# Two-layer conditioned trunk: convolution and pooling mixers with gated feed-forward layers

A Trainium2 kernel in Tile, and a series of changes to it. Each change is traced through the code, then its result is given.

The kernel carries 1024 positions in two chunks of 512 (A and B) through two layers, one with a 31-tap convolution mixer and one with a pooling mixer, each followed by a gated feed-forward of 22 blocks. Each call of `products` is three F32R matmuls on a high and a low part, accumulated mostly in the 6 PSUM banks of tag "mm"; convolution taps that `PE_TAPS` does not give to the tensor engine accumulate in 2 banks of tag "ca" on the Vector engine, or in SBUF windows on GpSimd. Work for the tensor engine is queued with `unit` and emitted by `run_units`, which loads weights ahead into 5 slots; between products `pace()` steps tasks for norms, taps and conditioning according to a clock model. Gated blocks that do not stay on chip are spilled to the DRAM tiles `gd` and fetched again for the down products. Tile derives semaphores and slot releases from the accesses, and `tc.add_manual_dep` adds further ordering edges.

## The inputs

The reference program's inputs, by name, type and shape:

~~~text
x: float32 [1, 1024, 1024]
c: float32 [1, 1024]
ada_w: float32 [2, 1024, 6144]
ada_b: float32 [2, 6144]
norm_mix_g: float32 [2, 1024]
norm_ffn_g: float32 [2, 1024]
conv_w1: float32 [1, 1024, 2048]
conv_b1: float32 [1, 2048]
conv_wdw: float32 [1, 31, 1024]
conv_bdw: float32 [1, 1024]
conv_ln_g: float32 [1, 1024]
conv_ln_b: float32 [1, 1024]
conv_w2: float32 [1, 1024, 1024]
conv_b2: float32 [1, 1024]
pool_w: float32 [1, 4, 256, 256]
pool_ls: float32 [1, 1024]
ffn_w_gate: float32 [2, 1024, 2816]
ffn_w_up: float32 [2, 1024, 2816]
ffn_w_down: float32 [2, 2816, 1024]
final_g: float32 [1024]
~~~

## The kernel

This version passes the check below. Parts that the changes do not touch are left out, as marked.

~~~python
import math
from contextlib import ExitStack, contextmanager
import concourse.bass as bass
import concourse.tile as tile
from concourse import mybir
from concourse.masks import make_identity
from concourse._compat import with_exitstack
F32 = mybir.dt.float32
F32R = mybir.dt.float32r
I32 = mybir.dt.int32
AF = mybir.ActivationFunctionType
ALU = mybir.AluOpType
MUL, ADD, SUB = ALU.mult, ALU.add, ALU.subtract
P = 128
D = 1024
S = 1024
KT = D // P
F = 2816
NF = F // P
DEPTH = 2
CW = 31
HALO = CW - 1
WINDOWS = (2, 4, 8, 16)
PHALO = max(WINDOWS) - 1
WSLOT = 544
EPS = 1e-6
CHUNKS = ((0, 512), (512, 512))
CENTRED = (0, 2, 3, 1, 5, 6, 4, 7)
ENDS = ((0, 256), (256, 256))
NP = NF // 2
GROUP = 4
ROUND = 4
HEADS = (9, 8)
ROUNDS = (2, 1)
W_BUFS = 5
RAW_BUFS = 3
ADA_BUFS = 2
BANKS = 6
HOLD = 1
FIRST = 4
SHARE = 1
HOLD_LN = 3
PE_TAPS = {6: 15, 7: CW}
DIAGS = 8
LOAD = {"load": 4.0, "slow": 6.0, "next": 4.0, "dots": 4.0}
ON_DVE = (1, 4)
AHEAD = 4
RECENT = 6
ENDING = 3
BESIDE = 12
HOLD_TAPS = 4
STRETCH = 1.2
LATER = 300
DELAY = {"stats": 2.75, "spread": 3.0, "soon": 0.5, "settled": 3.0, "later": 5.0, "root": 3.4}
DELAY_BEHIND = {"stats": 8, "spread": 4, "soon": 0.5, "settled": 3.0, "later": 8}
_COLS = {}
_n = 0
for _name, _w in (
# ... lines 59 to 64 left out
NVEC = _n
# ... lines 66 to 70 left out
PRICES = {
# ... lines 72 to 79 left out
class Engine:
    def __init__(self, eng, key, clock, prices, order):
        self.eng, self.key, self.clock, self.prices, self.order = eng, key, clock, prices, order
        self.spent = 0.0
# ... lines 84 to 97 left out
def trunk(ctx, tc, xT, c, vec, ada, adan, w1f, w1, wdg, w2, wgu, wdn, wpl, out):
# ... lines 99 to 101 left out
    V_ = Engine(nc.vector, "V", clock, PRICES["V"], lambda i: order(i))
    G_ = Engine(nc.gpsimd, "G", clock, PRICES["G"], lambda i: order(i))
    S_ = Engine(nc.scalar, "S", clock, PRICES["S"], lambda i: order(i))
# ... lines 105 to 108 left out
    def matmul(out, lhsT, rhs, start, stop, more=False):
        n = out.shape[-1]
        clock["PE"] += n / 2400 * (1 if rhs.dtype == F32R else 4) + 0.0025
        last_mm[0] = nc.tensor.matmul(out, lhsT, rhs, start=start, stop=stop, skip_group_check=more).ins.name
    def order(ins):
        if behind[0] and last_mm[0] is not None:
            tc.add_manual_dep(ins.ins, last_mm[0], edge, reason="behind the products")
        return ins
    class Dma:
        def dma_start(self, *a):
            return order(nc.sync.dma_start(*a))
# ... lines 120 to 126 left out
    def load_next(dst, src):
        d = nc.sync.dma_start(dst, src)
        if last_load[0] is not None:
            tc.add_manual_dep(d.ins, last_load[0], edge, reason="loads in order")
        last_load[0] = d.ins.name
    calm = [False]
    def either(n):
        if calm[0]:
            return V_
        now = clock["PE"]
        v, g = (max(clock[e], now) + engines[e].price("tensor_tensor", n) for e in "VG")
        return V_ if v <= g else G_
    cst = ctx.enter_context(tc.tile_pool(name="cst", bufs=1))
    slots = ctx.enter_context(tc.tile_pool(name="slots", bufs=KT))
    wts = ctx.enter_context(tc.tile_pool(name="wts", bufs=W_BUFS))
    raws = ctx.enter_context(tc.tile_pool(name="raws", bufs=RAW_BUFS))
    tmp = ctx.enter_context(tc.tile_pool(name="tmp", bufs=2))
    ps = ctx.enter_context(tc.tile_pool(name="ps", bufs=BANKS, space=bass.MemoryType.PSUM))
    dram = ctx.enter_context(tc.tile_pool(name="dram", bufs=1, space=bass.MemoryType.DRAM))
    uid = [0]
    def nm(s):
        uid[0] += 1
        return f"{s}_{uid[0]}"
    tasks = []
    lax = [False]
    stretch = [1.0]
    forced = [False]
    quiet, recent, beside, lows = [False], [], [], {}
    def step(t, e):
        behind[0] = not t.urgent
        before = {k: engines[k].spent for k in "VG"}
        with tc.high_priority(offset=0 if t.urgent else -LATER):
            moved = t.step(e)
        behind[0] = False
        if V_.spent > before["V"] and getattr(t, "dots", False):
            recent.append(V_.last.ins)
            del recent[:-RECENT]
        if V_.spent > before["V"] and isinstance(t, Taps) and t.ch.i:
            beside.append(V_.last.ins)
            del beside[:-BESIDE]
        for k in "VG":
            clock[k] += (stretch[0] - 1) * (engines[k].spent - before[k])
        return moved
    def pace(ahead=AHEAD):
        for t in [t for t in tasks if t.urgent or getattr(t, "free", False)]:
            while step(t, "V"):
                pass
        moved = True
        while moved and tasks:
# ... lines 176 to 179 left out
    def finish(*these):
        forced[0] = True
        for t in these:
            while not t.done:
                e = "V" if clock["V"] <= clock["G"] else "G"
                o = "VG"[e == "V"]
                if not any(step(q, e) for q in [t] + tasks) and not any(step(q, o) for q in [t] + tasks):
                    raise RuntimeError("nothing moves")
                clock["PE"] = max(clock["PE"], min(clock["V"], clock["G"]))
        forced[0] = False
    class Task:
        def __init__(self, gen, urgent=False, at=None):
            self.gen, self.done, self.urgent, self.until, self.mark = gen, False, urgent, 0.0, None
            tasks.insert(0 if urgent else len(tasks) if at is None else at, self)
        def step(self, e):
            if e != "V" or self.done or clock["PE"] < self.until and not forced[0]:
                return False
            try:
                if self.mark is None:
                    self.mark = clock["PE"] - V_.spent
                said = next(self.gen)
                if said == "wait":
                    return False
                if said in LOAD:
                    self.until = clock["PE"] + LOAD[said]
                elif said == "root":
                    self.until, self.mark = clock["PE"] + DELAY[said], None
                elif said is not None:
                    self.until = (self.mark + V_.spent if self.urgent else max(clock["V"], clock["S"])) + (DELAY if self.urgent or not lax[0] else DELAY_BEHIND)[said]
                    self.mark = None
            except StopIteration:
                self.done = True
                tasks.remove(self)
            return True
    chunks = A, B = [Chunk(0), Chunk(1)]
    TMPW = max(n for _, n in CHUNKS)
    def block(tag, name, dt=F32R):
        pool, bufs = (raws, RAW_BUFS if tag == "raw" else ADA_BUFS) if tag in ("raw", "ada") else (slots, KT if tag[0] == "h" else KT // 2)
        return pool.tile([P, 2, 512], dt, tag=tag, name=nm(name), bufs=bufs)
    def pair(tag, name):
        t = block(tag, name)
        return t[:, 0], t[:, 1]
    def wpair(ch, name, dt=F32):
        return slots.tile([P, 2, WSLOT], dt, tag=f"u{ch.i}", name=nm(name), bufs=KT // 2)
    def wslot(ch, name, p):
        if st.get((name, "pair", ch.i), (None,))[0] != p // 2:
            st[name, "pair", ch.i] = p // 2, wpair(ch, name)
        return st[name, "pair", ch.i][1][:, p % 2, : ch.width]
    def bank(name):
        return ps.tile([P, 512], F32, tag="mm", name=nm(name))
    def spare_bank(name):
        return ps.tile([P, 512], F32, tag="ca", name=nm(name), bufs=2)
    alt = [0]
    def output(name, spread):
        if spread:
            alt[0] += 1
# ... lines 236 to 238 left out
    def temp(n, name="t", bufs=0):
        t = tmp.tile([P, TMPW], F32, tag=name if bufs else "t", name=nm(name), bufs=bufs or 4)
        return t[:, :n]
    def window(n, name):
        t = tmp.tile([P, PHALO + TMPW], F32, tag="win", name=nm(name), bufs=3)
        return t[:, :n]
    cact = cst.tile([P, D], F32, name="cact")
    vecs = cst.tile([P, NVEC], F32, name="vecs")
    xp = [[block(f"x{ch.i}", "x", F32) for k in range(KT // 2)] for ch in chunks]
    x = [[pairs[k // 2][:, k % 2] for k in range(KT)] for pairs in xp]
    xd = [dram.tile([KT // 2, P, 2, 512], F32, name=f"xd_{i}") for i in range(2)]
    gd = [[[dram.tile([P, 2, 512], F32, name=f"gd_{l}_{i}_{f}") for f in range(NF)] for i in range(2)] for l in range(DEPTH)]
    rd = [[dram.tile([P, 2, 512], F32, name=f"rd_{l}_{f}") for f in range(NP)] for l in range(DEPTH)]
    def x_out(ch):
        for m in range(KT // 2):
            sync.dma_start(xd[ch.i][m], xp[ch.i][m])
    def x_in(ch):
        for m in range(KT // 2):
            xp[ch.i][m] = block(f"x{ch.i}", "x", F32)
            sync.dma_start(xp[ch.i][m], xd[ch.i][m])
        x[ch.i][:] = [xp[ch.i][k // 2][:, k % 2] for k in range(KT)]
    for k in range(KT // 2):
        load_next(xp[0][k], xT[0, :, 2 * k : 2 * k + 2])
    crow = raws.tile([P, D], F32, tag="raw", name="crow")[0:1]
    nc.scalar.dma_start(crow, c)
    ones = cst.tile([P, P], F32, name="ones")
    V_.memset(ones, 1.0 / D)
    S_.activation(tmp.tile([P, 16], F32, tag="col0", name="first_act", bufs=1)[:, 0:1], ones[:, 0:1], AF.Silu)
    ident = cst.tile([P, P], F32, name="ident")
    make_identity(nc, ident)
    recip = cst.tile([P, PHALO], F32, name="recip")
    for t in range(PHALO):
        G_.memset(recip[:, t : t + 1], 1.0 / (t + 1))
    ccols = cst.tile([P, KT, 32], F32, name="ccols")
    quarters = cst.tile([P, 4], F32, name="quarters")
# ... lines 274 to 277 left out
    def V(name, j, n=1):
        b = _COLS[name] + j
        return vecs[:, b : b + n]
    mod = cst.tile([P, DEPTH * 6 * KT], F32, name="mod")
    gains = cst.tile([P, 4, DEPTH * KT], F32, name="gains")
    scale_m, scale_f, gate_m, gate_f = (gains[:, i] for i in range(4))
    gate_b = cst.tile([P, KT], F32, name="gate_b")
    uhalo = cst.tile([P, KT, HALO], F32, name="uhalo")
# ... lines 286 to 290 left out
    def ada_load(src, queue=sync):
        w = raws.tile([P, D], F32, tag="ada", name=nm("adaw"), bufs=ADA_BUFS)
        queue.dma_start(w, src)
        return w
    def ada_task(l, js, pause=None, first=None):
        def gen():
            todo = [(j, k) for j in js for k in range(KT)]
            ws = [ada_load(ada[(l * 6 + j) * KT + k], soft) for j, k in todo[:ADA_BUFS]]
            for i, (j, k) in enumerate(todo):
                yield first if first and i == 0 else pause or ("next" if lax[0] else "slow")
                ada_dot(ws.pop(0), l, j, k)
                if i + ADA_BUFS < len(todo):
                    j2, k2 = todo[i + ADA_BUFS]
                    ws.append(ada_load(ada[(l * 6 + j2) * KT + k2], soft))
                if k == KT - 1:
                    ada_post(l, j, 0, KT, G_)
                    ada_done.add((l, j))
        task = Task(gen(), False, 0)
        task.dots = True
        return task
    ada_done = set()
    def ada_post(l, j, k, n, eng):
        b = (l * 6 + j) * KT + k
        m = mod[:, b : b + n]
        eng.tensor_tensor(m, m, V("ada_b", b, n), op=ADD)
        ada_gains(l, j, k, n, eng)
# ... lines 317 to 332 left out
    Q = D // 4
# ... lines 334 to 364 left out
    def shift(l, j, k):
        b = (l * 6 + j) * KT + k
        return mod[:, b : b + 1]
    def load_weight(src, n=D, load=nc.sync.dma_start, summed=False):
        raw = raws.tile([P, D], F32, tag="raw", name=nm("raw"))[:, :n]
        dst = raw if len(src.shape) == 2 else raw.rearrange("p (a b) -> p a b", a=src.shape[1])
        load(dst, src)
        wt = wts.tile([P, 2, D], F32R, tag="w", name=nm("w"))
        S_.copy(wt[:, 0, :n], raw)
        if summed:
            S_.activation(wt[:, 1, :n], raw, AF.Copy, scale=-1.0)
            low = wt[:, 1, :n]
            order(nc.gpsimd.dma_start(low if len(src.shape) == 2 else low.rearrange("p (a b) -> p a b", a=src.shape[1]), src, accum_op=ADD))
            clock["G"] = max(clock["G"], clock["PE"]) + 1.0
            return wt
        (V_ if st.get("own") else either(n)).tensor_tensor(wt[:, 1, :n], raw, wt[:, 0, :n].bitcast(F32), op=SUB)
        if st.get("own"):
            lows[id(wt)] = V_.last.ins, wt
        return wt
    def products(out, wt, k, act, first, last, o=0, n=None, more=False):
        wk = slice(k * P, (k + 1) * P)
        for i, (wp, a) in enumerate(((0, 0), (0, 1), (1, 0))):
            cols = act[a][:, o : o + n] if n else act[a]
            matmul(out, wt[:, wp, wk], cols, start=first and i == 0, stop=last and i == 2, more=more)
    def rsqrt(v, y, t):
        V_.tensor_scalar(y.bitcast(I32), v.bitcast(I32), 1, None, op0=ALU.logical_shift_right)
        V_.tensor_scalar(y.bitcast(I32), y.bitcast(I32), -1, 0x5F3759DF, op0=MUL, op1=ADD)
        yield
        for _ in range(3):
            V_.tensor_tensor(t, v, y, op=MUL)
            yield
            V_.scalar_tensor_tensor(t, t, -0.5, y, op0=MUL, op1=MUL)
            yield
            V_.scalar_tensor_tensor(y, t, 1.5, y, op0=ADD, op1=MUL)
            yield
    def mean_rsqrt(acc, n, keep=False, when="stats", loose=False, early=False):
        count = n // P
        yield when
        b = bank("var")
        for i in range(count):
            matmul(b[:, i : i + 1], acc[:, i * P : (i + 1) * P], ones[:, 0:1], start=True, stop=True)
        v, t = b[:, :count], b[:, 16 : 16 + count]
        V_.tensor_scalar(v, v, EPS, None, op0=ADD)
        col = tmp.tile([P, 16], F32, tag="col1", name=nm("col"), bufs=1)[:, :count]
        for _ in rsqrt(v, col, t):
            if loose:
                yield
        done = V_.last.ins.name
        for ins in [] if loose else recent + (beside if early else []) + [lows[id(wt)][0] for wt in st.get("loaded", [])[1:] if id(wt) in lows]:
            tc.add_manual_dep(ins, done, edge, reason="behind the root")
        recent.clear()
        yield "spread" if loose else "root"
        r = spare_bank("rstd") if "taps_done" in st else bank("rstd")
        for i in range(count):
            matmul(r[:, i * P : (i + 1) * P], col[:, i : i + 1].broadcast_to([P, P]), ident, start=True, stop=True)
        r = r[:, :n]
        if not keep:
            return r
        held = temp(n, "ny", 2)
        S_.copy(held, r)
        return held
    def biased(ch):
        for k in range(KT):
            S_.activation(x[ch.i][k], x[ch.i][k], AF.Identity, bias=gate_b[:, k : k + 1])
    class Squares:
        def __init__(self, ch, psum=False):
            self.ch, self.acc, self.psum, self.waiting = ch, None, psum, []
        def square(self, k):
# ... lines 433 to 435 left out
            else:
                sq = temp(ch.n)
                self.waiting.append(sq)
            S_.activation(sq, x[ch.i][k], AF.Square)
        def sum(self, last):
# ... lines 441 to 444 left out
        def add(self, k):
            self.square(k)
            if k:
                self.sum(k == KT - 1)
    def sum_sq(srcs, n):
        acc = None
        for s in srcs:
            if acc is None:
                acc = temp(n, "acc", 2)
                S_.activation(acc, s, AF.Square)
            else:
                sq = temp(n)
                S_.activation(sq, s, AF.Square)
                V_.tensor_tensor(acc, acc, sq, op=ADD)
            yield
        return acc
    def xsub(ch, k, o, n):
        return x[ch.i][k][:, o : o + n]
    def rms(ch, keep=False):
        acc = yield from sum_sq(x[ch.i], ch.n)
        return (yield from mean_rsqrt(acc, ch.n, keep))
    def now(gen):
        while True:
            try:
                next(gen)
            except StopIteration as e:
                return e.value
    def modulated(ch, l, ffn, h, rstd, k):
        lk = l * KT + k
        t = temp(ch.n)
        sc = (scale_f if ffn else scale_m)[:, lk : lk + 1]
        sh = shift(l, 3 if ffn else 0, k)
        V_.scalar_tensor_tensor(t, x[ch.i][k], sc, rstd, op0=MUL, op1=MUL)
        hi, lo = h[k]
        S_.activation(hi, t, AF.Identity, bias=sh)
        V_.scalar_tensor_tensor(lo, t, sh, hi.bitcast(F32), op0=ADD, op1=SUB)
    def norm(ch, l, ffn, key, keep=False, squares=None):
        blocks = [block(f"h{ch.i}", "h") for _ in range(KT)]
        h = st[key] = [(b[:, 0], b[:, 1]) for b in blocks]
        st["blocks", ch.i] = blocks
        if squares is not None:
            rstd = yield from mean_rsqrt(squares.acc, ch.n, keep, loose=ch.i and not l)
        else:
            rstd = yield from rms(ch, keep)
        quiet[0] = ffn and not l
        for k in range(KT):
            if k == HOLD_TAPS:
                quiet[0] = False
            modulated(ch, l, ffn, h, rstd, k)
            yield
    units = []
    def unit(emit, *weights):
        units.append((weights, emit))
    def direct(src):
        return lambda: load_weight(src)
    def run_units(cap, early):
        queue = [w for ws, _ in units for w in ws]
        loaded = st["loaded"] = list(early)
        del queue[: len(early)]
        used = [0]
        def ahead(free):
            while queue and len(loaded) + used[0] - free < cap:
                src = queue.pop(0)
                loaded.append(src() if callable(src) else load_weight(src, summed=True))
                if len(loaded) > 1:
                    break
        def give():
            used[0] -= 1
            ahead(0)
        for ws, emit in units:
            def take():
                ahead(0)
                used[0] += 1
                return loaded.pop(0)
            if emit.__name__ == "kept":
                emit(take, give)
            else:
                emit(take)
                used[0] -= len(ws)
                ahead(0)
            pace()
# ... lines 526 to 532 left out
    def conv_glu(ch, p, ba, bg):
# ... lines 534 to 536 left out
        if ch.i == 0 and PE_TAPS.get(p) == CW:
# ... lines 538 to 540 left out
            for part in (hi, lo):
                G_.memset(part[:, HALO - 2 : HALO].bitcast(F32), 0.0)
            S_.copy(hi[:, HALO:], ba)
            V_.tensor_tensor(lo[:, HALO:], ba, hi[:, HALO:].bitcast(F32), op=SUB)
            S_.copy(uhalo[:, p, :], ba[:, ch.n - HALO :])
            return
        V_.scalar_tensor_tensor(u[:, HALO:], ba, V("conv_b1", p), sg, op0=ADD, op1=MUL)
        if ch.i == 0:
            V_.scalar_tensor_tensor(uhalo[:, p, :], ba[:, ch.n - HALO :], V("conv_b1", p), sg[:, ch.n - HALO :], op0=ADD, op1=MUL)
    def conv_in(*todo, fine=4):
        def emit(take):
            got = {}
            for each in todo:
                if each is None:
                    finish(T["norm_b"])
                    continue
                ch, p = each
                conv_u(ch, p)
                wts = got.setdefault(p, [])
                b = [bank("a"), bank("g")]
                for i in range(2):
                    if len(wts) == i:
                        wts.append(take())
                    for k in range(KT):
                        products(b[i], wts[i], k, st["h", ch.i][k], k == 0, k == KT - 1)
                        if k % fine == fine - 1:
                            pace()
                conv_glu(ch, p, *b)
                if ch.i == 0 and PE_TAPS.get(p, 0) < CW:
                    T["taps", 0, p] = Taps(A, p)
                if ch.i == 0 and p == KT - 1:
                    for q in PE_TAPS:
                        if PE_TAPS[q] < CW:
                            split_u(q)
        tiles = list(dict.fromkeys(e[1] for e in todo if e))
        unit(emit, *[w1[p, i] for p in tiles for i in range(2)])
# ... lines 577 to 604 left out
    class Taps:
        def __init__(self, ch, p):
            self.ch, self.p, self.done, self.urgent = ch, p, False, False
            self.acc, self.part, self.other = None, None, None
            others = tap_groups(p) if ch.i == 0 and p in PE_TAPS else []
            self.todo, self.awaits = [j for j in range(CW - 1) if not any(j in js for js in others)], bool(others)
            tasks.append(self)
        def step(self, e):
            ch, p = self.ch, self.p
            n = ch.n
            u = st["u", ch.i, p]
            w = lambda j: V("conv_wdw", j * KT + p)
            if self.done or quiet[0]:
                return False
            if self.todo:
                if e == "V" and self.acc is None and sum(isinstance(t, Taps) and t.acc is not None for t in tasks) >= 2:
                    return False
                if e == "G":
                    if self.acc is None and self.part is None and sum(isinstance(t, Taps) and t.part is not None for t in tasks) >= 2:
                        return False
                    if len(self.todo) <= 2:
                        return False
                j = self.todo.pop(0)
                if e == "V":
                    src = u[:, j : j + n]
                    if self.acc is None:
                        self.acc = spare_bank("ca")
                        V_.tensor_scalar(self.acc, src, w(j), V("conv_bdw", p), op0=MUL, op1=ADD)
                    else:
                        V_.scalar_tensor_tensor(self.acc, src, w(j), self.acc, op0=MUL, op1=ADD)
                    twin = [t for t in tasks if isinstance(t, Taps)][:2]
                    if len(twin) == 2 and twin[0] is self:
                        i, k = (tasks.index(t) for t in twin)
                        tasks[i], tasks[k] = tasks[k], tasks[i]
                elif self.part is None:
                    self.part = window(n, "pa")
                    G_.tensor_scalar(self.part, u[:, j : j + n], w(j), 0.0, op0=MUL, op1=ADD)
                else:
                    pr = temp(n, "pr")
                    S_.activation(pr, u[:, j : j + n], AF.Copy, scale=w(j))
                    G_.tensor_tensor(self.part, self.part, pr, op=ADD)
                return True
            if e != "V" or self.awaits and self.other is None:
                return False
            d = u[:, HALO : HALO + n]
            if self.part is not None:
                V_.tensor_tensor(self.acc, self.part, self.acc, op=ADD)
            V_.scalar_tensor_tensor(d, d, w(CW - 1), self.acc, op0=MUL, op1=ADD)
            if self.awaits:
                V_.tensor_tensor(d, d, self.other, op=ADD)
            self.done = True
            tasks.remove(self)
            left = st["taps", ch.i]
            left[p] = True
            return True
# ... lines 660 to 668 left out
    def layer_norm_silu(ch):
# ... lines 670 to 688 left out
        if ch.i == 0:
            yield from centred(vs, b, n)
        else:
            for k in range(KT):
                V_.tensor_tensor(vs[k], vs[k], b, op=SUB)
                yield
        quiet[0] = not ch.i
        acc = yield from sum_sq([vs[k] for k in CENTRED], n)
        quiet[0] = False
        recent.clear()
        if ch.i == 0:
            for ins in beside:
                tc.add_manual_dep(ins, V_.last.ins.name, edge, reason="behind the sums")
            recent.extend(beside[2:])
            beside.clear()
        rstd = yield from mean_rsqrt(acc, n, when="settled" if ch.i else "stats", early=not ch.i)
        S_.activation(tmp.tile([P, 16], F32, tag="col0", name=nm("col"), bufs=1)[:, 0:1], acc[:, 0:1], AF.Silu)
        hv = [pair(f"h{ch.i}", "v") for _ in range(KT)]
        sws = []
        def low(k):
            (V_ if ch.i else (G_, V_)[k % 2]).tensor_tensor(hv[k][1], sws[k], hv[k][0].bitcast(F32), op=SUB)
        for k in range(KT):
            V_.tensor_tensor(vs[k], vs[k], rstd, op=MUL)
            sw = temp(n)
            sws.append(sw)
            S_.activation(sw, vs[k], AF.Silu, bias=V("conv_ln_b", k), scale=V("conv_ln_g", k))
# ... lines 715 to 727 left out
    def conv_out(ch, squares, then=None):
        def done(d, b):
            update(ch, d, b, gate_m, 0)
            squares.add(d)
        def emit_of(ds):
            def emit(take):
                wts = [take() for _ in ds]
                bs = [bank("y") for _ in ds]
                for k in range(KT):
                    for wt, b in zip(wts, bs):
                        products(b, wt, k, st["v", ch.i][k], k == 0, k == KT - 1)
                    if len(ds) > 1:
                        pace()
                for d, b in zip(ds, bs):
                    done(d, b)
            return emit
        for ds in [(0, 1) if ch.i else (0,), *(() if ch.i else ((1,),)), *((d,) for d in range(2, KT))]:
            unit(emit_of(ds), *[direct(w2[d]) if ch.i and d > 1 else w2[d] for d in ds])
            if then is not None and ds[0] == 0:
                unit(then)
    def pool_h(ch, l):
        hp = st["hp", ch.i] = [wslot(ch, "hp", k) for k in range(KT)]
        for k in range(KT):
            if ch.i == 0:
                G_.memset(hp[k][:, :PHALO], 0.0)
            else:
                G_.tensor_copy(hp[k][:, :PHALO], phalo[:, k, :])
        n = ch.n
        rstd = yield from rms(ch, True)
        for k in range(KT):
            lk = l * KT + k
            t = temp(n)
            V_.scalar_tensor_tensor(t, x[ch.i][k], scale_m[:, lk : lk + 1], rstd, op0=MUL, op1=MUL)
            S_.activation(hp[k][:, PHALO : PHALO + n], t, AF.Identity, bias=shift(l, 0, k))
            yield
        if ch.i == 0:
            for k in range(KT):
                G_.tensor_copy(phalo[:, k, :], hp[k][:, ch.n : ch.n + PHALO])
# ... lines 766 to 806 left out
    def split(t, dst, eng=None):
        S_.copy(dst[:, 0], t)
        (eng or either(t.shape[-1])).tensor_tensor(dst[:, 1], t, dst[:, 0].bitcast(F32), op=SUB)
    def quarter(l, fp, i, tag):
        raw = block(tag, "raw", F32).rearrange("p a b -> p (a b)")
        nc.sync.dma_start(raw, wgu[l, fp, i])
        return raw
    def two_banks(name):
        return bank(name), bank(name)
    def gated(l, i, f, g, u, kept=False):
        t = temp(512)
        S_.activation(t, g, AF.Silu)
# ... lines 819 to 823 left out
        else:
            soft.dma_start(gd[l][i][f], both.bitcast(F32))
    def head(l, fp, kept=False):
        bs = []
        def first(take):
            wt, h = take(), st["h", 0]
            bs.extend(two_banks("p"))
# ... lines 831 to 839 left out
            sync.dma_start(rd[l][fp], r)
        def second(take):
            wt, h = take(), st["h", 0]
            for o, b in enumerate(bs):
                for j in range(4):
                    products(b, wt, 4 * o + j, h[4 + j], False, j == 3, more=True)
                pace()
            gated(l, 0, 2 * fp, *bs, kept)
        def way(src, near):
            return direct(src) if near else src
        return (first, way(wgu[l, fp, 0], fp % ROUND < 2)), (second, way(wgu[l, fp, 1], fp % ROUND == 0))
    def in_turn(l, fps, kept=False, behind_it=None):
        for fp in fps:
            first, second = head(l, fp, kept)
            unit(*first)
            if behind_it:
                unit(*behind_it)
            behind_it = second
        if behind_it:
            unit(*behind_it)
    def combined(src, summed=False):
        wt = wts.tile([P, 2, D], F32R, tag="w", name=nm("w"))
        if summed:
            S_.copy(wt[:, 0], src)
            S_.activation(wt[:, 1], src, AF.Copy, scale=-1.0)
            order(nc.gpsimd.dma_start(wt[:, 1], src, accum_op=ADD))
            clock["G"] = max(clock["G"], clock["PE"]) + 0.9
            return wt
        split(src, wt)
        lows[id(wt)] = V_.last.ins, wt
        return wt
    def joint_weights(l, fp):
        w = {}
        def added(i, src):
            order(nc.gpsimd.dma_start(w[i], wgu[l, fp, src], accum_op=ADD))
            clock["G"] = max(clock["G"], clock["PE"]) + 0.9
        def s2():
            for i in (0, 3, 2, 1):
                w[i] = quarter(l, fp, i, "u1")
            added(0, 2)
            added(2, 3)
            w[4] = block("u0", "s2", F32).rearrange("p a b -> p (a b)")
            either(D).tensor_tensor(w[4], w[0], w[3], op=ADD)
            return combined(w[4])
        def s1():
            return combined(w[2], fp == 0)
        def s3():
            return combined(w[0], fp == 0)
        def s4():
            either(D).tensor_tensor(w[1], w[1], w[4], op=ADD)
            return combined(w[1], fp == 0)
        def a22():
            return combined(w[3], fp == 0)
        return s2, s1, s3, s4, a22
    def joint(l, fp):
        c = {}
        def part(name, banks, after, again, before=None):
            def emit(take):
                if before is not None:
                    before()
                if not again:
                    c[banks] = two_banks(banks)
# ... lines 902 to 912 left out
        def load():
            c["r1"] = [tmp.tile([P, TMPW], F32, tag=tag, name=nm("r1"), bufs=2) for tag in ("acc", "ny")]
# ... lines 915 to 949 left out
    def combinations(l, squares):
        hb = st["hb"] = [block("h1", "hb", F32) for _ in range(4)]
        T = st["T"] = {name: {} for name in ("t1", "t2", "n3", "b22", "n4")}
# ... lines 953 to 955 left out
        def then(name, *args, **kw):
            d = getattr(V_, name)(*args, **kw)
            if last[0] is not None:
                tc.add_manual_dep(d.ins, last[0], edge, reason="in this order")
            last[0] = d.ins.name
        def normed(j):
            for k in (4 + j, j):
                t = hb[j][:, k // 4]
                then("scalar_tensor_tensor", t, x[1][k], scale_f[:, lk + k : lk + k + 1], rstd, op0=MUL, op1=MUL)
                S_.activation(t, t, AF.Identity, bias=shift(l, 3, k))
        def sums(j):
            then("tensor_tensor", af[j][:, 0], af[j][:, 0], hb[j][:, 0], op=SUB)
            t2[j] = window(512, "t2") if j < 3 else temp(512)
            then("tensor_tensor", t2[j], af[j][:, 0], hb[j][:, 1], op=ADD)
            high("t2", j, t2[j], "h1")
        def high(name, j, t, tag):
            both[name, j] = b = block(tag, name)
            S_.copy(b[:, 0], t)
            T[name][j] = b[:, 0], b[:, 1]
        def low(name, j, t):
# ... lines 976 to 1001 left out
    def third(take):
        hb = st["hb"]
        for j in range(4):
            d = V_.tensor_tensor(hb[j][:, 0], hb[j][:, 0], hb[j][:, 1], op=SUB)
            tc.add_manual_dep(d.ins, st["chain"], edge, reason="behind the first two")
# ... lines 1007 to 1012 left out
    def fours(fs):
        n = -(-len(fs) // GROUP)
        cuts = [-(-len(fs) * i // n) for i in range(n + 1)]
        return [fs[i:j] for i, j in zip(cuts, cuts[1:])]
    def fetch(ch, l, fs, tag):
        def emit(take):
            for f in fs:
                t = block(tag, "g")
                sync.dma_start(t.bitcast(F32), gd[l][ch.i][f])
                st["g", ch.i, f] = t[:, 0], t[:, 1]
        return emit
    def down(ch, l, fs, then=()):
        def half(d0, wd):
            def kept(take, give):
                gs = [st["g", ch.i, f] for f in fs]
                last = len(gs) - 1
# ... lines 1029 to 1047 left out
    def ending(ch, l, fs):
        def scaled(k, o, n, rstd, eng):
            xs = xsub(ch, k, o, n)
            eng.tensor_tensor(xs, xs, rstd, op=MUL)
            if k % 2:
                (nc.scalar if k % 4 == 1 else nc.sync).dma_start(
                    out[:, k - 1 : k + 1, ch.t0 + o : ch.t0 + o + n], xp[ch.i][k // 2][:, :, o : o + n])
        def normed(o, n, acc, last):
            steps = mean_rsqrt(acc, n)
            for said in steps:
                if said in ("stats", "root"):
                    yield
                if said == "root":
                    break
            for k in range(KT):
                S_.activation(xsub(ch, k, o, n), xsub(ch, k, o, n), AF.Copy, scale=V("final_g", k))
            r = now(steps)
            held = temp(n, "ny", 2)
            S_.copy(held, r)
            with tc.high_priority(offset=0 if last else -LATER):
                for k in range(KT):
                    if k % 3 == 2 if last else k % 4 != 1:
                        scaled(k, o, n, held, G_)
                    else:
                        scaled(k, o, n, r, V_)
        def emit(take):
            wd = [take() for _ in fs]
            gs = [st["g", ch.i, f] for f in fs]
            behind_it = iter(())
            for s, (o, n) in enumerate(ENDS):
                acc = temp(n, "acc", 2)
                banks = {}
                for d in range(KT):
                    if d % 2 == 0:
                        banks = {q: bank("dn") for q in (d, d + 1)}
                        for i, (g, wt) in enumerate(zip(gs, wd)):
                            for q, b in banks.items():
                                products(b[:, :n], wt, q, g, i == 0, i == len(gs) - 1, o, n)
                    b = banks[d]
                    xs = xsub(ch, d, o, n)
                    V_.scalar_tensor_tensor(xs, b[:, :n], gate_f[:, l * KT + d : l * KT + d + 1], xs, op0=MUL, op1=ADD)
                    sq = temp(n) if d else acc
                    S_.activation(sq, xs, AF.Square)
                    if d:
                        V_.tensor_tensor(acc, acc, sq, op=ADD)
                    if d == 3:
                        next(behind_it, None)
                    pace()
                earlier, behind_it = behind_it, normed(o, n, acc, s == len(ENDS) - 1)
                next(behind_it)
                for _ in earlier:
                    pass
            for _ in behind_it:
                pass
        return emit, tuple(direct(wdn[l, f]) for f in fs)
    def final(ch):
        acc = yield from sum_sq(x[ch.i], ch.n)
        rstd = yield from mean_rsqrt(acc, ch.n, True)
        for k in range(KT):
            xs = x[ch.i][k]
            V_.scalar_tensor_tensor(xs, xs, V("final_g", k), rstd, op0=MUL, op1=MUL)
            nc.sync.dma_start(out[:, k, ch.t0 : ch.t0 + ch.n], xs)
            yield
# ... lines 1111 to 1133 left out
    scale_b = cst.tile([P, KT], F32, name="scale_b")
    G_.tensor_scalar(scale_b, V("ada_b", KT, KT), 1.0, None, op0=ADD)
    ada_m = ada.rearrange("(l j k) p d -> l k p j d", l=DEPTH, j=6)
    def ada_pair(k):
        w = wts.tile([P, 2, D], F32, tag="w", name=nm("adaw"))
# ... lines 1139 to 1142 left out
    tc.add_manual_dep(V_.last.ins, summed, edge, reason="behind the sums")
# ... lines 1144 to 1148 left out
    for k in range(KT + 1):
        if k < KT:
            if k:
                w = ada_pair(k)
                ada_dot(w[:, 1], 0, 1, k)
                if k > 1:
                    tc.add_manual_dep(V_.last.ins, t_last, edge, reason="behind the first norm")
                dots = [V_.last.ins]
        if k > 0:
# ... lines 1158 to 1160 left out
            if 1 < k < KT:
                tc.add_manual_dep(V_.last.ins, dot, edge, reason="the scalar engine's part takes that long")
            for q in range(2 * FIRST):
                products(fb[q], wt, q, h_a[k - 1], k == 1, k == KT)
        if k < KT:
            ada_dot(w[:, 0], 0, 0, k)
            tc.add_manual_dep(V_.last.ins, low_last if k else rstd_last, edge, reason="behind the first norm")
            if k == 1:
                tc.add_manual_dep(dots[0], low_last, edge, reason="behind the first values")
# ... lines 1170 to 1188 left out
    T = {}
    def put(name, gen, urgent=False):
        def emit(take):
            T[name] = Task(gen(), urgent)
        unit(emit)
    def need(*names):
        unit(lambda take: finish(*(T[n] for n in names)))
# ... lines 1196 to 1256 left out
    unit(scale_done)
    unit(lambda take: T.__setitem__("norm_a", Task(norm(A, 0, True, ("h", 0), squares=sq_a), True)))
    for p in rest[len(rest) - HOLD :]:
        conv_in((B, p), fine=2)
        taps(B, p)
    need("norm_a")
    def at_feed_forward(take):
        stretch[0] = STRETCH
        G_.prices = {**PRICES["G"], "": (0.15, 0.0021, 0.06)}
    unit(at_feed_forward)
    unit(lambda take: T.__setitem__("ln_b", Task(layer_norm_silu(B), False, 0)))
    def downs(ch, l, fs, tag, inserted={}, ready=False):
        groups = fours(fs)
        if not ready:
            unit(fetch(ch, l, groups[0], tag))
        for i, g in enumerate(groups):
            then = (fetch(ch, l, groups[i + 1], tag),) if i + 1 < len(groups) else ()
            down(ch, l, g, then)
            if i in inserted:
                inserted[i]()
    def heads(l, n, first):
        for r in range(ROUNDS[l]):
            fps = range(r * ROUND, (r + 1) * ROUND)
            in_turn(l, fps, True)
            if r == 0:
                first()
            down(A, l, [2 * q for q in fps])
        if l:
            unit(lambda take: x_out(A))
            put("whole", lambda: whole(l))
            in_turn(l, range(ROUNDS[l] * ROUND, n))
            return None
        in_turn(l, range(ROUNDS[l] * ROUND, n - 1))
        first, second = head(l, n - 1)
        unit(*first)
        return second
    def all_joint(l, n, first=None, behind_it=None):
        unit(lambda take: x_out(B))
        need("whole")
        unit(lambda take: T.__setitem__("comb", Task(combinations(l, st["sq"]), True)))
        in_turn(l, range(n, NP), behind_it=behind_it)
        need("comb")
        rest = [2 * q for q in range(ROUNDS[l] * ROUND, NP)] + list(range(1, NF, 2))
        for fp in range(NP):
            joint(l, fp)
            if fp == 0:
                unit(lambda take: x_in(A))
                if first is not None:
                    first()
            if fp == NP - 2:
                unit(fetch(A, l, fours(rest)[0], "h1"))
        return rest
    def conv_b():
        need("ln_b")
        sq_b = Squares(B, True)
        def spilled(take):
            x_out(A)
            T["whole"] = Task(whole(0))
        conv_out(B, sq_b, spilled)
        unit(lambda take: st.__setitem__("sq", sq_b))
    def first_head():
        unit(lambda take: finish(T["ada_f"]))
        unit(lambda take: biased(B))
    unit(lambda take: st.__setitem__("own", True))
    half_head = heads(0, HEADS[0], first_head)
    conv_b()
    unit(lambda take: stretch.__setitem__(0, 1.0))
    unit(lambda take: st.__setitem__("taps_done", True))
    rest = all_joint(0, HEADS[0], lambda: unit(lambda take: T.__setitem__(("ada", 1), ada_task(1, range(6)))), half_head)
    def pool(ch):
        st["mx"] = True
        yield from pool_h(ch, 1)
        for k in range(KT):
            yield from pool_mixed(ch, k)
    downs(A, 0, rest, "h1", {0: lambda: unit(lambda take: x_in(B))}, True)
    unit(lambda take: lax.__setitem__(0, True))
    def pool_start(ch):
        if ch.i == 0:
            ada_need((1, 0), (1, 1), (1, 2))
        put(("pool", ch.i), lambda: pool(ch))
    def pool_end(ch):
# ... lines 1338 to 1345 left out
        else:
            unit(lambda take: st.__setitem__("sq", sq[0]))
    downs(B, 0, list(range(NF)), "h1", {0: lambda: pool_start(A), 4: lambda: pool_end(A)})
    need("norm_a")
    pool_start(B)
    heads(1, HEADS[1], lambda: None)
    unit(lambda take: calm.__setitem__(0, True))
    pool_end(B)
    rest = all_joint(1, HEADS[1])
    downs(A, 1, rest, "h1", {0: lambda: unit(lambda take: x_in(B))}, True)
    downs(B, 1, list(range(NF - ENDING)), "h1", {0: lambda: put("final_a", lambda: final(A))})
    unit(fetch(B, 1, list(range(NF - ENDING, NF)), "h1"))
    e, ws = ending(B, 1, list(range(NF - ENDING, NF)))
    unit(e, *ws)
    run_units(W_BUFS, early)
def kernel(x, c, ada_w, ada_b, norm_mix_g, norm_ffn_g, conv_w1, conv_b1, conv_wdw, conv_bdw, conv_ln_g,
           conv_ln_b, conv_w2, conv_b2, pool_w, pool_ls, ffn_w_gate, ffn_w_up, ffn_w_down, final_g):
    import numpy as np
    import concourse.bacc as _bacc
    from concourse.bass_utils import run_bass_kernel_spmd as _run
    A = lambda a: np.ascontiguousarray(np.asarray(a))
    rows = lambda a: np.asarray(a).reshape(-1, P)
# ... lines 1368 to 1399 left out
    for name, a in arrays.items():
        feed[f"in_{name}_dram"] = a
        args.append(nc.dram_tensor(f"in_{name}_dram", a.shape, mybir.dt.from_np(a.dtype), kind="ExternalInput").ap())
    args.append(nc.dram_tensor("out_0_dram", (P, KT, S), F32, kind="ExternalOutput").ap())
# ... lines 1404 to 1409 left out
~~~

## The check

Each version is built for the chip and then run in the instruction-level simulator with its race detector on. The run must end, and the outputs must be finite and agree with the reference within bounds. A version can fail by a data race (a PSUM bank conflict among them), a semaphore race, a deadlock, NaN or inf, wrong values, a read of memory that it has not written, or a refusal by the build. The simulator fills memory that was never written with NaN and refuses most reads of bytes that still belong to an earlier tile. Tile gives a tile its slot at its first write; tiles of one tag take their slots in the order in which the code first writes them, while other ready work may be reordered; a deadlock over slots is found when the kernel is built.

## Change 1, to the kernel above

This one passes the check and is taken as given; some later changes start from it.

~~~diff
--- before.py
+++ after.py
@@ -46,8 +46,6 @@
 ON_DVE = (1, 4)
 AHEAD = 4
 RECENT = 6
-ENDING = 3
-BESIDE = 12
 HOLD_TAPS = 4
 STRETCH = 1.2
 LATER = 300
@@ -151,7 +149,7 @@
     lax = [False]
     stretch = [1.0]
     forced = [False]
-    quiet, recent, beside, lows = [False], [], [], {}
+    quiet, recent, lows = [False], [], {}
     def step(t, e):
         behind[0] = not t.urgent
         before = {k: engines[k].spent for k in "VG"}
@@ -161,9 +159,6 @@
         if V_.spent > before["V"] and getattr(t, "dots", False):
             recent.append(V_.last.ins)
             del recent[:-RECENT]
-        if V_.spent > before["V"] and isinstance(t, Taps) and t.ch.i:
-            beside.append(V_.last.ins)
-            del beside[:-BESIDE]
         for k in "VG":
             clock[k] += (stretch[0] - 1) * (engines[k].spent - before[k])
         return moved
@@ -397,7 +392,7 @@
             yield
             V_.scalar_tensor_tensor(y, t, 1.5, y, op0=ADD, op1=MUL)
             yield
-    def mean_rsqrt(acc, n, keep=False, when="stats", loose=False, early=False):
+    def mean_rsqrt(acc, n, keep=False, when="stats", loose=False):
         count = n // P
         yield when
         b = bank("var")
@@ -410,7 +405,7 @@
             if loose:
                 yield
         done = V_.last.ins.name
-        for ins in [] if loose else recent + (beside if early else []) + [lows[id(wt)][0] for wt in st.get("loaded", [])[1:] if id(wt) in lows]:
+        for ins in [] if loose else recent + [lows[id(wt)][0] for wt in st.get("loaded", [])[1:] if id(wt) in lows]:
             tc.add_manual_dep(ins, done, edge, reason="behind the root")
         recent.clear()
         yield "spread" if loose else "root"
@@ -547,7 +542,7 @@
         V_.scalar_tensor_tensor(u[:, HALO:], ba, V("conv_b1", p), sg, op0=ADD, op1=MUL)
         if ch.i == 0:
             V_.scalar_tensor_tensor(uhalo[:, p, :], ba[:, ch.n - HALO :], V("conv_b1", p), sg[:, ch.n - HALO :], op0=ADD, op1=MUL)
-    def conv_in(*todo, fine=4):
+    def conv_in(*todo):
         def emit(take):
             got = {}
             for each in todo:
@@ -563,7 +558,7 @@
                         wts.append(take())
                     for k in range(KT):
                         products(b[i], wts[i], k, st["h", ch.i][k], k == 0, k == KT - 1)
-                        if k % fine == fine - 1:
+                        if k % 4 == 3:
                             pace()
                 conv_glu(ch, p, *b)
                 if ch.i == 0 and PE_TAPS.get(p, 0) < CW:
@@ -696,12 +691,7 @@
         acc = yield from sum_sq([vs[k] for k in CENTRED], n)
         quiet[0] = False
         recent.clear()
-        if ch.i == 0:
-            for ins in beside:
-                tc.add_manual_dep(ins, V_.last.ins.name, edge, reason="behind the sums")
-            recent.extend(beside[2:])
-            beside.clear()
-        rstd = yield from mean_rsqrt(acc, n, when="settled" if ch.i else "stats", early=not ch.i)
+        rstd = yield from mean_rsqrt(acc, n, when="settled" if ch.i else "stats")
         S_.activation(tmp.tile([P, 16], F32, tag="col0", name=nm("col"), bufs=1)[:, 0:1], acc[:, 0:1], AF.Silu)
         hv = [pair(f"h{ch.i}", "v") for _ in range(KT)]
         sws = []
@@ -848,15 +838,15 @@
         def way(src, near):
             return direct(src) if near else src
         return (first, way(wgu[l, fp, 0], fp % ROUND < 2)), (second, way(wgu[l, fp, 1], fp % ROUND == 0))
-    def in_turn(l, fps, kept=False, behind_it=None):
+    def in_turn(l, fps, kept=False):
+        behind_it = None
         for fp in fps:
             first, second = head(l, fp, kept)
             unit(*first)
             if behind_it:
                 unit(*behind_it)
             behind_it = second
-        if behind_it:
-            unit(*behind_it)
+        unit(*behind_it)
     def combined(src, summed=False):
         wt = wts.tile([P, 2, D], F32R, tag="w", name=nm("w"))
         if summed:
@@ -965,7 +955,7 @@
                 S_.activation(t, t, AF.Identity, bias=shift(l, 3, k))
         def sums(j):
             then("tensor_tensor", af[j][:, 0], af[j][:, 0], hb[j][:, 0], op=SUB)
-            t2[j] = window(512, "t2") if j < 3 else temp(512)
+            t2[j] = temp(512)
             then("tensor_tensor", t2[j], af[j][:, 0], hb[j][:, 1], op=ADD)
             high("t2", j, t2[j], "h1")
         def high(name, j, t, tag):
@@ -1257,7 +1247,7 @@
     unit(scale_done)
     unit(lambda take: T.__setitem__("norm_a", Task(norm(A, 0, True, ("h", 0), squares=sq_a), True)))
     for p in rest[len(rest) - HOLD :]:
-        conv_in((B, p), fine=2)
+        conv_in((B, p))
         taps(B, p)
     need("norm_a")
     def at_feed_forward(take):
@@ -1284,17 +1274,12 @@
         if l:
             unit(lambda take: x_out(A))
             put("whole", lambda: whole(l))
-            in_turn(l, range(ROUNDS[l] * ROUND, n))
-            return None
-        in_turn(l, range(ROUNDS[l] * ROUND, n - 1))
-        first, second = head(l, n - 1)
-        unit(*first)
-        return second
-    def all_joint(l, n, first=None, behind_it=None):
+        in_turn(l, range(ROUNDS[l] * ROUND, n))
+    def all_joint(l, n, first=None):
         unit(lambda take: x_out(B))
         need("whole")
         unit(lambda take: T.__setitem__("comb", Task(combinations(l, st["sq"]), True)))
-        in_turn(l, range(n, NP), behind_it=behind_it)
+        in_turn(l, range(n, NP))
         need("comb")
         rest = [2 * q for q in range(ROUNDS[l] * ROUND, NP)] + list(range(1, NF, 2))
         for fp in range(NP):
@@ -1318,11 +1303,11 @@
         unit(lambda take: finish(T["ada_f"]))
         unit(lambda take: biased(B))
     unit(lambda take: st.__setitem__("own", True))
-    half_head = heads(0, HEADS[0], first_head)
+    heads(0, HEADS[0], first_head)
     conv_b()
     unit(lambda take: stretch.__setitem__(0, 1.0))
     unit(lambda take: st.__setitem__("taps_done", True))
-    rest = all_joint(0, HEADS[0], lambda: unit(lambda take: T.__setitem__(("ada", 1), ada_task(1, range(6)))), half_head)
+    rest = all_joint(0, HEADS[0], lambda: unit(lambda take: T.__setitem__(("ada", 1), ada_task(1, range(6)))))
     def pool(ch):
         st["mx"] = True
         yield from pool_h(ch, 1)
@@ -1353,9 +1338,9 @@
     pool_end(B)
     rest = all_joint(1, HEADS[1])
     downs(A, 1, rest, "h1", {0: lambda: unit(lambda take: x_in(B))}, True)
-    downs(B, 1, list(range(NF - ENDING)), "h1", {0: lambda: put("final_a", lambda: final(A))})
-    unit(fetch(B, 1, list(range(NF - ENDING, NF)), "h1"))
-    e, ws = ending(B, 1, list(range(NF - ENDING, NF)))
+    downs(B, 1, list(range(NF - 2)), "h1", {0: lambda: put("final_a", lambda: final(A))})
+    unit(fetch(B, 1, [NF - 2, NF - 1], "h1"))
+    e, ws = ending(B, 1, [NF - 2, NF - 1])
     unit(e, *ws)
     run_units(W_BUFS, early)
 def kernel(x, c, ada_w, ada_b, norm_mix_g, norm_ffn_g, conv_w1, conv_b1, conv_wdw, conv_bdw, conv_ln_g,
~~~

## Change 2, on top of change 1

~~~diff
--- before.py
+++ after.py
@@ -46,11 +46,10 @@
 ON_DVE = (1, 4)
 AHEAD = 4
 RECENT = 6
-HOLD_TAPS = 4
 STRETCH = 1.2
 LATER = 300
-DELAY = {"stats": 2.75, "spread": 3.0, "soon": 0.5, "settled": 3.0, "later": 5.0, "root": 3.4}
-DELAY_BEHIND = {"stats": 8, "spread": 4, "soon": 0.5, "settled": 3.0, "later": 8}
+DELAY = {"stats": 2.75, "spread": 3.0, "soon": 0.5, "settled": 2.0, "later": 5.0, "root": 3.4}
+DELAY_BEHIND = {"stats": 8, "spread": 4, "soon": 0.5, "settled": 2.0, "later": 8}
 _COLS = {}
 _n = 0
 for _name, _w in (
@@ -156,7 +155,7 @@
         with tc.high_priority(offset=0 if t.urgent else -LATER):
             moved = t.step(e)
         behind[0] = False
-        if V_.spent > before["V"] and getattr(t, "dots", False):
+        if V_.spent > before["V"] and (isinstance(t, Taps) or getattr(t, "dots", False)):
             recent.append(V_.last.ins)
             del recent[:-RECENT]
         for k in "VG":
@@ -392,7 +391,7 @@
             yield
             V_.scalar_tensor_tensor(y, t, 1.5, y, op0=ADD, op1=MUL)
             yield
-    def mean_rsqrt(acc, n, keep=False, when="stats", loose=False):
+    def mean_rsqrt(acc, n, keep=False, when="stats"):
         count = n // P
         yield when
         b = bank("var")
@@ -402,13 +401,12 @@
         V_.tensor_scalar(v, v, EPS, None, op0=ADD)
         col = tmp.tile([P, 16], F32, tag="col1", name=nm("col"), bufs=1)[:, :count]
         for _ in rsqrt(v, col, t):
-            if loose:
-                yield
+            pass
         done = V_.last.ins.name
-        for ins in [] if loose else recent + [lows[id(wt)][0] for wt in st.get("loaded", [])[1:] if id(wt) in lows]:
+        for ins in recent + [lows[id(wt)][0] for wt in st.get("loaded", [])[1:] if id(wt) in lows]:
             tc.add_manual_dep(ins, done, edge, reason="behind the root")
         recent.clear()
-        yield "spread" if loose else "root"
+        yield "root"
         r = spare_bank("rstd") if "taps_done" in st else bank("rstd")
         for i in range(count):
             matmul(r[:, i * P : (i + 1) * P], col[:, i : i + 1].broadcast_to([P, P]), ident, start=True, stop=True)
@@ -478,13 +476,10 @@
         h = st[key] = [(b[:, 0], b[:, 1]) for b in blocks]
         st["blocks", ch.i] = blocks
         if squares is not None:
-            rstd = yield from mean_rsqrt(squares.acc, ch.n, keep, loose=ch.i and not l)
+            rstd = yield from mean_rsqrt(squares.acc, ch.n, keep)
         else:
             rstd = yield from rms(ch, keep)
-        quiet[0] = ffn and not l
         for k in range(KT):
-            if k == HOLD_TAPS:
-                quiet[0] = False
             modulated(ch, l, ffn, h, rstd, k)
             yield
     units = []
@@ -690,7 +685,6 @@
         quiet[0] = not ch.i
         acc = yield from sum_sq([vs[k] for k in CENTRED], n)
         quiet[0] = False
-        recent.clear()
         rstd = yield from mean_rsqrt(acc, n, when="settled" if ch.i else "stats")
         S_.activation(tmp.tile([P, 16], F32, tag="col0", name=nm("col"), bufs=1)[:, 0:1], acc[:, 0:1], AF.Silu)
         hv = [pair(f"h{ch.i}", "v") for _ in range(KT)]
@@ -731,9 +725,9 @@
                 for d, b in zip(ds, bs):
                     done(d, b)
             return emit
-        for ds in [(0, 1) if ch.i else (0,), *(() if ch.i else ((1,),)), *((d,) for d in range(2, KT))]:
+        for ds in [(0, 1), *((d,) for d in range(2, KT))]:
             unit(emit_of(ds), *[direct(w2[d]) if ch.i and d > 1 else w2[d] for d in ds])
-            if then is not None and ds[0] == 0:
+            if then is not None and len(ds) > 1:
                 unit(then)
     def pool_h(ch, l):
         hp = st["hp", ch.i] = [wslot(ch, "hp", k) for k in range(KT)]
~~~

The change records `Taps` instructions in `recent`, drops `loose`, `HOLD_TAPS` and a `recent.clear()` in `layer_norm_silu`, and pairs the first two outputs of `conv_out` for both chunks. Two things are to be checked: whether every instruction in `recent` that `mean_rsqrt` places behind `done` is independent of what `done` needs, and whether the paired `conv_out` unit's weights and banks fit their slots.

`step` now appends `V_.last.ins` for every `Taps` step on V, and `recent` keeps the newest 6 entries; only `ada_task` steps enter beside them, and only `mean_rsqrt` still clears the list. Chunk B's taps finish with `V_.scalar_tensor_tensor(d, d, w(CW - 1), self.acc, op0=MUL, op1=ADD)` on B's `u`, and `layer_norm_silu(B)` sums the squares of those results, less their mean, into `acc`. With the clear after `sum_sq` removed, B's last taps are still listed at that root, and `tc.add_manual_dep(ins, done, edge, reason="behind the root")` makes them wait for `done`. `done` waits for `rsqrt`, the "var" matmuls and `acc`, and `acc` waits for those taps. One listed tap closes the circle.

B's four `u` pairs then keep all 4 slots of "u1", so `quarter(l, fp, i, "u1")` gets none. The down products of A and head 8, which the tensor engine has behind B's stuck norm, cannot consume their weights in the 5 "w" slots, and two early `r1` tiles fill "ny".

The paired `conv_out` unit needs 2 of 5 weight slots and 2 of 6 banks. It fits and plays no part; the build stops in a deadlock.

Verdict: it deadlocks.

Result: the version deadlocked.

~~~text
DeadlockException: Deadlock detected!
Tile raw_707_4546 (needed by I-4547, InstDMACopy from kernel.py::796) is waiting for a slot of tag 'u1' of pool 'slots' (bufs=4); all of that tag's slots are held by u_186_1211, u_216_1428, u_288_1946, u_349_2256.
Tile r1_818_5225 (needed by I-5227, InstDMACopy from kernel.py::116) is waiting for a slot of tag 'ny' of pool 'tmp' (bufs=2); all of that tag's slots are held by r1_751_4804, r1_789_5027.
Tile w_638_4094 (needed by I-4095, InstTensorCopy from kernel.py::91) is waiting for a slot of tag 'w' of pool 'wts' (bufs=5); all of that tag's slots are held by w_592_3770, w_600_3822, w_608_3870, w_613_3911, w_617_3946.
[cut]
~~~

## Change 3, on top of change 1

~~~diff
--- before.py
+++ after.py
@@ -494,7 +494,7 @@
         return lambda: load_weight(src)
     def run_units(cap, early):
         queue = [w for ws, _ in units for w in ws]
-        loaded = st["loaded"] = list(early)
+        loaded = list(early)
         del queue[: len(early)]
         used = [0]
         def ahead(free):
@@ -609,7 +609,7 @@
             n = ch.n
             u = st["u", ch.i, p]
             w = lambda j: V("conv_wdw", j * KT + p)
-            if self.done or quiet[0]:
+            if self.done:
                 return False
             if self.todo:
                 if e == "V" and self.acc is None and sum(isinstance(t, Taps) and t.acc is not None for t in tasks) >= 2:
~~~

The change keeps `run_units`' `loaded` list out of `st` and lets `Taps.step` proceed while `quiet[0]` is set. Two things are to be checked: whether `Taps` steps emitted among the sums and norms take slots of tags "t", "win" and "ca" without a circular wait, and whether `mean_rsqrt` stays correct with `st.get("loaded", [])` supplying no `lows` edges.

`quiet[0]` was set during the sums of A's `layer_norm_silu` and the first `HOLD_TAPS` steps of the layer-0 feed-forward `norm`. There `sum_sq` and `modulated` emit the last reader of each "t" tile in the step that writes it. A `Taps` step on G does the same: `S_.activation` writes `pr` and the next line reads it. None of the 4 "t" slots these lines use therefore depends on a later step. `part` and `acc` live across steps, but the unchanged `>= 2` counts admit two `acc`, and a third `part` only for a task that already has an `acc`, against 2 "ca" and 3 "win" slots. Their readers use `u`, `vecs` and each other, nothing from the sums, and `order` points only at a matmul already emitted. No circle forms.

`st.get("loaded", [])[1:]` is empty, so the edge list is `recent` alone, which only `ada_task` steps enter. The `lows` edges only held weight subtractions behind `done`; the root reads none of them: `b` comes from `acc` and `ones`, `col` from `b`, `r` from `col` and `ident`. `ahead` and `take` share the local `loaded`, so weights are handed out in queue order.

Verdict: it passes the check.

Result: the version passed the check.

## Change 4, to the kernel above

~~~diff
--- before.py
+++ after.py
@@ -1318,11 +1318,11 @@
         unit(lambda take: finish(T["ada_f"]))
         unit(lambda take: biased(B))
     unit(lambda take: st.__setitem__("own", True))
-    half_head = heads(0, HEADS[0], first_head)
+    heads(0, HEADS[0], first_head)
     conv_b()
     unit(lambda take: stretch.__setitem__(0, 1.0))
     unit(lambda take: st.__setitem__("taps_done", True))
-    rest = all_joint(0, HEADS[0], lambda: unit(lambda take: T.__setitem__(("ada", 1), ada_task(1, range(6)))), half_head)
+    rest = all_joint(0, HEADS[0], lambda: unit(lambda take: T.__setitem__(("ada", 1), ada_task(1, range(6)))))
     def pool(ch):
         st["mx"] = True
         yield from pool_h(ch, 1)
@@ -1353,9 +1353,9 @@
     pool_end(B)
     rest = all_joint(1, HEADS[1])
     downs(A, 1, rest, "h1", {0: lambda: unit(lambda take: x_in(B))}, True)
-    downs(B, 1, list(range(NF - ENDING)), "h1", {0: lambda: put("final_a", lambda: final(A))})
-    unit(fetch(B, 1, list(range(NF - ENDING, NF)), "h1"))
-    e, ws = ending(B, 1, list(range(NF - ENDING, NF)))
+    downs(B, 1, list(range(NF - 2)), "h1", {0: lambda: put("final_a", lambda: final(A))})
+    unit(fetch(B, 1, [NF - 2, NF - 1], "h1"))
+    e, ws = ending(B, 1, [NF - 2, NF - 1])
     unit(e, *ws)
     run_units(W_BUFS, early)
 def kernel(x, c, ada_w, ada_b, norm_mix_g, norm_ffn_g, conv_w1, conv_b1, conv_wdw, conv_bdw, conv_ln_g,
~~~

The change ignores the value returned by `heads(0, ...)`, no longer passes `half_head` to `all_joint`, and shortens the final group from three down blocks to two. Two things are to be checked: whether the last two `fetch` and `ending` groups cover every block of chunk B once, and whether the `second` half of each layer-0 head is queued, so each `gd[0][0][f]` fetched has been written.

`NF` is 22. `downs(B, 1, list(range(NF - 2)), ...)` covers blocks 0 to 19 in five groups of four, and the last `fetch` and `ending` take 20 and 21 with two weights. Each block of chunk B is used once, so this place holds.

`HEADS[0]` is 9, and two rounds of `ROUND = 4` use heads 0 to 7. In `heads(0, ...)` the call `in_turn(l, range(ROUNDS[l] * ROUND, n - 1))` is `range(8, 8)` and queues nothing. Then `head(l, n - 1)` makes head 8; its `first` is queued and its `second` is only returned. The caller drops it, and `all_joint` starts `in_turn(l, range(n, NP), behind_it=behind_it)` with None and queues heads 9 and 10 alone.

That `second` holds `gated(l, 0, 2 * fp, *bs, kept)`, whose unkept branch writes `gd[0][0][16]`. `rest` begins 16, 18, 20, 1, and the unit `fetch(A, l, fours(rest)[0], "h1")` reads `gd[0][0][16]`, a DRAM tile nothing has written. The simulator fills unwritten memory with NaN, so all of it is NaN.

Verdict: it produces NaN or inf.

Result: the version produced NaN or inf.

~~~text
NonfiniteError: gd_0_0_16_105 has 131072 nan elements, 100%
~~~

## Change 5, on top of change 1

~~~diff
--- before.py
+++ after.py
@@ -46,11 +46,10 @@
 ON_DVE = (1, 4)
 AHEAD = 4
 RECENT = 6
-HOLD_TAPS = 4
 STRETCH = 1.2
 LATER = 300
-DELAY = {"stats": 2.75, "spread": 3.0, "soon": 0.5, "settled": 3.0, "later": 5.0, "root": 3.4}
-DELAY_BEHIND = {"stats": 8, "spread": 4, "soon": 0.5, "settled": 3.0, "later": 8}
+DELAY = {"stats": 2.75, "spread": 3.0, "soon": 0.5, "settled": 2.0, "later": 5.0, "root": 3.4}
+DELAY_BEHIND = {"stats": 8, "spread": 4, "soon": 0.5, "settled": 2.0, "later": 8}
 _COLS = {}
 _n = 0
 for _name, _w in (
@@ -156,7 +155,7 @@
         with tc.high_priority(offset=0 if t.urgent else -LATER):
             moved = t.step(e)
         behind[0] = False
-        if V_.spent > before["V"] and getattr(t, "dots", False):
+        if V_.spent > before["V"] and (isinstance(t, Taps) or getattr(t, "dots", False)):
             recent.append(V_.last.ins)
             del recent[:-RECENT]
         for k in "VG":
@@ -392,7 +391,7 @@
             yield
             V_.scalar_tensor_tensor(y, t, 1.5, y, op0=ADD, op1=MUL)
             yield
-    def mean_rsqrt(acc, n, keep=False, when="stats", loose=False):
+    def mean_rsqrt(acc, n, keep=False, when="stats"):
         count = n // P
         yield when
         b = bank("var")
@@ -402,13 +401,12 @@
         V_.tensor_scalar(v, v, EPS, None, op0=ADD)
         col = tmp.tile([P, 16], F32, tag="col1", name=nm("col"), bufs=1)[:, :count]
         for _ in rsqrt(v, col, t):
-            if loose:
-                yield
+            pass
         done = V_.last.ins.name
-        for ins in [] if loose else recent + [lows[id(wt)][0] for wt in st.get("loaded", [])[1:] if id(wt) in lows]:
+        for ins in recent + [lows[id(wt)][0] for wt in st.get("loaded", [])[1:] if id(wt) in lows]:
             tc.add_manual_dep(ins, done, edge, reason="behind the root")
         recent.clear()
-        yield "spread" if loose else "root"
+        yield "root"
         r = spare_bank("rstd") if "taps_done" in st else bank("rstd")
         for i in range(count):
             matmul(r[:, i * P : (i + 1) * P], col[:, i : i + 1].broadcast_to([P, P]), ident, start=True, stop=True)
@@ -478,13 +476,10 @@
         h = st[key] = [(b[:, 0], b[:, 1]) for b in blocks]
         st["blocks", ch.i] = blocks
         if squares is not None:
-            rstd = yield from mean_rsqrt(squares.acc, ch.n, keep, loose=ch.i and not l)
+            rstd = yield from mean_rsqrt(squares.acc, ch.n, keep)
         else:
             rstd = yield from rms(ch, keep)
-        quiet[0] = ffn and not l
         for k in range(KT):
-            if k == HOLD_TAPS:
-                quiet[0] = False
             modulated(ch, l, ffn, h, rstd, k)
             yield
     units = []
@@ -731,9 +726,9 @@
                 for d, b in zip(ds, bs):
                     done(d, b)
             return emit
-        for ds in [(0, 1) if ch.i else (0,), *(() if ch.i else ((1,),)), *((d,) for d in range(2, KT))]:
+        for ds in [(0, 1), *((d,) for d in range(2, KT))]:
             unit(emit_of(ds), *[direct(w2[d]) if ch.i and d > 1 else w2[d] for d in ds])
-            if then is not None and ds[0] == 0:
+            if then is not None and len(ds) > 1:
                 unit(then)
     def pool_h(ch, l):
         hp = st["hp", ch.i] = [wslot(ch, "hp", k) for k in range(KT)]
~~~

The change records `Taps` instructions in `recent`, drops `loose` and `HOLD_TAPS`, shortens "settled", and pairs the first two outputs of `conv_out` for both chunks. Two things are to be checked: whether chunk A's paired `conv_out` unit can hold two weights and two "mm" banks across `pace()`, and whether no `Taps` instruction that `mean_rsqrt` places behind `done` is one that `done` itself needs.

`emit_of((0, 1))` takes two weights and two `bank("y")` tiles, against 5 slots of "w" and 6 "mm" banks. No root is pending there; the conditioning task that `pace()` steps asks for an "mm" bank of its own, which still leaves the total under six. The "y" banks are filled from weights already taken and from `st["v", 0]`, and `done(d, b)` reads both straight after the `k` loop. The unit fits.

`Taps` results lie in a chunk's `u`. They reach a root through the sums of `layer_norm_silu`, or later through `conv_out` into `x`. In `layer_norm_silu` the line `recent.clear()` still stands between `sum_sq` and `mean_rsqrt`, so every tap whose result was summed is dropped before this root makes its edges. Taps that enter during `yield when` at A's root are B's: they write B's `u` and a "ca" bank, while `done` reads A's `acc`, an "mm" bank and `col`.

Roots on `x` after `conv_out` come behind that clear for their own chunk, and earlier norms square an `x` that no tap has reached. No listed tap feeds its `done`, and until `taps_done` a root takes its banks from "mm", not the "ca" banks that listed taps hold.

Verdict: it passes the check.

Result: the version passed the check.
